# A change to a kernel

A Trainium2 kernel in raw Bass. Each change is traced through the code before it is run; then its result is given, and at the end why.

## The inputs

From the reference program:

~~~python
D_MODEL = 1024
BATCH = 1
SEQ = 1024
DEPTH = 1
DEC_BATCH = 8
DEC_SEQ = 1
PAST_LEN = 8192
PAGE_SIZE = 128
D_ATTN = D_MODEL // 2
D_CONV = D_MODEL // 2
N_HEADS = 8
HEAD_DIM = D_ATTN // N_HEADS
N_KV_HEADS = N_HEADS
N_IDX_HEADS = 8
IDX_DIM = 64
TOPK_MAX = 256
CONV_W = 31
N_BUCKETS = 32
MAX_DISTANCE = 128
Q_BLOCK = 128
EPS = 1e-6
D_IN_PROJ = 2 * D_ATTN + 2 * N_KV_HEADS * HEAD_DIM + N_IDX_HEADS * IDX_DIM + IDX_DIM + N_IDX_HEADS + 3 * D_CONV
kernel_name = "hymba_dsa_conformer_decode_step"
_drawn_inputs = setup_inputs
def setup_inputs(seed: int = 0) -> dict:
    key = jax.random.key(seed)
    ks = jax.random.split(key, 20)
    n_pages = PAST_LEN // PAGE_SIZE
    n_phys = (DEC_BATCH * n_pages * 5) // 4
    nrm = jax.random.normal
    f32 = jnp.float32
    x_prompt = nrm(ks[0], (BATCH, SEQ, D_MODEL), f32)
    x_sample = nrm(ks[1], (DEC_BATCH, DEC_SEQ, D_MODEL), f32)
    cache_k = nrm(ks[2], (DEPTH, n_phys, PAGE_SIZE, N_KV_HEADS, HEAD_DIM), f32)
    cache_v = nrm(ks[3], (DEPTH, n_phys, PAGE_SIZE, N_KV_HEADS, HEAD_DIM), f32)
    cache_k_idx = nrm(ks[4], (DEPTH, n_phys, PAGE_SIZE, IDX_DIM), f32)
    state_conv = 0.5 * nrm(ks[5], (DEPTH, DEC_BATCH, CONV_W - 1, D_CONV), f32)
    page_table = jax.random.permutation(ks[6], n_phys)[:DEC_BATCH * n_pages].reshape(DEC_BATCH, n_pages).astype(jnp.int32)
    rel_bias = 0.5 * nrm(ks[7], (N_BUCKETS, N_HEADS), f32)
    norm_g = 1.0 + 0.05 * nrm(ks[8], (DEPTH, D_MODEL), f32)
    w_in = nrm(ks[9], (DEPTH, D_MODEL, D_IN_PROJ), f32) * (D_MODEL ** -0.5)
    q_norm_g = 1.0 + 0.05 * nrm(ks[10], (DEPTH, HEAD_DIM), f32)
    k_norm_g = 1.0 + 0.05 * nrm(ks[11], (DEPTH, HEAD_DIM), f32)
    dw_w = nrm(ks[12], (DEPTH, CONV_W, D_CONV), f32) * (CONV_W ** -0.5)
    dw_b = 0.02 * nrm(ks[13], (DEPTH, D_CONV), f32)
    ln_g = 1.0 + 0.05 * nrm(ks[14], (DEPTH, D_CONV), f32)
    ln_b = 0.02 * nrm(ks[15], (DEPTH, D_CONV), f32)
    w_out = nrm(ks[16], (DEPTH, D_ATTN + D_CONV, D_MODEL), f32) * ((D_ATTN + D_CONV) ** -0.5)
    return {'x_prompt': x_prompt, 'x_sample': x_sample, 'cache_k': cache_k, 'cache_v': cache_v,
            'cache_k_idx': cache_k_idx, 'state_conv': state_conv, 'page_table': page_table,
            'rel_bias': rel_bias, 'norm_g': norm_g, 'w_in': w_in, 'q_norm_g': q_norm_g,
            'k_norm_g': k_norm_g, 'dw_w': dw_w, 'dw_b': dw_b, 'ln_g': ln_g, 'ln_b': ln_b,
            'w_out': w_out}
def setup_inputs(seed=0):
    import zlib
    import numpy as np
    out = dict(_drawn_inputs(seed))
    spreads = {}
    factors = {'rel_bias': 3.054, 'q_norm_g': 8.0, 'dw_b': 5.588, 'ln_g': 3.714, 'ln_b': 8.0}
    for name, (base, spread) in spreads.items():
        noise = np.random.default_rng([zlib.crc32(name.encode()), seed]).standard_normal(out[name].shape)
        drawn = base * np.exp(spread * noise) if base else spread * noise
        out[name] = jnp.asarray(drawn.astype(out[name].dtype))
    for name, factor in factors.items():
        out[name] = (out[name] * factor).astype(out[name].dtype)
    return out
~~~

## The kernel

This version passes the check below. Parts that the changes do not touch are left out, as marked.

~~~python
import concourse.bass as bass
from concourse import mybir
F32 = mybir.dt.float32
BF16 = mybir.dt.bfloat16
U16 = mybir.dt.uint16
U32 = mybir.dt.uint32
I32 = mybir.dt.int32
ALU = mybir.AluOpType
ACT = mybir.ActivationFunctionType
AXX = mybir.AxisListType.X
P = 128
D = 1024
KC = D // P
SEQ = 1024
NT = SEQ // P
NB = 8
ROWS = SEQ + NB
H = 8
HD = 64
DA = H * HD
TOPK = 256
PAST = 8192
PAGE = 128
# ... lines 24 to 26 left out
CW = 31
NBK = 32
NEG = -3.0e38
MASKED = -1.0e30
EPS = 1e-6
BAND = 2 * P
FW = 3 * P
# ... lines 34 to 40 stand in the diff
    n = np.arange(0, PAST + 1)
    nf = np.maximum(n, 1).astype(np.float32)
    large = 16 + (np.log(nf / np.float32(16)) / np.float32(math.log(8.0)) * np.float32(16)).astype(np.int32)
    b = np.where(n < 16, n, np.minimum(large, NBK - 1))
    return b, [int(np.argmax(b >= m)) for m in range(NBK)]
def constants():
# ... lines 47 to 78 left out
    new = np.zeros((P, P))
# ... lines 80 to 93 left out
class PsumPlan:
# ... lines 95 to 101 left out
        before = [(self.ds[u], self.n[u]) for u in self.units if self.n[u] and self.units[u] & self.units[unit]]
# ... lines 103 to 105 left out
    def full(self, tag):
        u, n = self.at[tag]
        return self.fs[u], n
    def drained(self, tag):
        u, n = self.at[tag]
        return self.ds[u], n
    def fill_sem(self, tag):
        return self.fs[self.at[tag][0]]
    def drain_sem(self, tag):
        return self.ds[self.at[tag][0]]
def build(nc, offs, x_prompt, x_sample, cache_k, cache_v, cache_ki, state_conv, page_table, rel_bias, norm_g,
# ... lines 117 to 119 left out
    zs = nc.dram_tensor("decode_q", [NB, 512], F32, kind="Internal").ap()
    scd = nc.dram_tensor("decode_scores", [NB * PAST], F32, kind="Internal").ap()
# ... lines 122 to 132 left out
    def sb(name, shape, dt, off=None):
        return nc.alloc_sbuf_tensor_at(name, shape, dt, offset=region(nbytes(shape, dt)) if off is None else off)
    rXT = region(KC * ROWS * 4)
# ... lines 136 to 138 left out
    rQI = region(4 * SEQ * 4)
    rGC = region(4 * SEQ * 4)
# ... lines 141 to 144 left out
    rKV = region(8256)
# ... lines 146 to 150 left out
    sgj = sb("sgj", [P, 3, SEQ], BF16, rQK)
    qT = sb("qT", [P, 4, SEQ], F32, rQK)
    meq = sb("meq", [P, SEQ], BF16, rQK + 13408)
    lnsq = sb("lnsq", [P, 4, SEQ], F32, rQK)[:, :, 512:SEQ]
    kT = sb("kT", [P, 4, SEQ], F32, rQK + 16384)
# ... lines 156 to 162 stand in the diff
    Qb = sb("Qb", [P, 4, 2, 4, 8], F32, rGC + 12288)
    Wb = sb("Wb", [P, 4, 4, 4], F32, rGC + 13312)
    wrep = sb("wrep", [NB, 16, 8], F32, rGC + 13568)
    rows34 = sb("rows34", [CW + 3, 512], F32, rGC + 14080)
    kiS = sb("kiS", [NB, HD], F32, rGC + 16128)
# ... lines 168 to 173 stand in the diff
    product = sb("product", [P, 2, SEQ], F32, rV)
    sc16 = [sb("sc16a", [16, 32, 2, 16], F32, rKV), sb("sc16b", [16, 32, 2, 16], F32, rV + 8192)]
    uT = sb("uT", [P, 4, CW - 1 + SEQ], F32, rU)
    conv = uT[:, :, CW - 1:CW - 1 + SEQ]
# ... lines 178 to 182 left out
    zN = sb("zN", [P, 2, 512], F32, rKV)
    nsq = sb("nsq", [P, 512], F32, rKV + 4096)
    ulast = sb("ulast", [CW - 1, 512], F32, rKV)
    unew = sb("unew", [NB, 512], F32, rKV + 4096)
    xs = sb("xs", [NB, D], F32, rKV)
    eqm = sb("eqm", [P, SEQ], BF16, rKV)
# ... lines 189 to 195 stand in the diff
    OH = sb("OH", [P, 2, TOPK], F32, rQK + 6240)
    OA = sb("OA", [P, TOPK], F32, rQK + 8288)
    iota = sb("iota", [P, TOPK], F32, rQK + 9312)
    rbB = sb("rbB", [P, NBK, H], F32, rQK + 10336)
# ... lines 200 to 218 stand in the diff
        kat[0] += (nbytes(shape, dt) + 31) // 32 * 32
        assert kat[0] <= rKI + SEQ * 4
# ... lines 221 to 226 stand in the diff
    Cc = sb("Cc", [P, NC], F32)
    def const(k, rows=P):
        a, n = offs[k]
        return Cc[0:rows, a:a + n]
    ident = const("ident")
# ... lines 232 to 241 left out
    sT = sb("sT", [P, 4, 4, NB], F32)
# ... lines 243 to 264 left out
    dsc = sb("dsc", [P, 8], F32)
# ... lines 266 to 269 left out
    isn8 = sk("isn8", [P, 8, 8], F32)
    s64 = sk("s64", [64, 24], F32)
    pn8 = sk("pn8", [NB, 24], F32)
    mixS = sk("mixS", [P, 8, NB], F32)
    cS = sk("cS", [P, 4, NB], F32)
    cSq = sk("cSq", [P, 4, NB], F32)
    rS = sk("rS", [P, 2, NB], F32)
# ... lines 277 to 282 stand in the diff
        a = sum((j + 1) * P for j in range(2, i))
        return SC[:, a:a + (i + 1) * P]
    ps = nc.alloc_psum_tensor("ps", [P, 8, 512], F32)
    units = {f"b{i}": {i} for i in range(8)}
    units["SA"] = {0, 1}
    units["SB"] = {2, 3}
    plan = PsumPlan(nc, units)
    bank = {u: min(b) for u, b in units.items()}
    def pt(tag):
        return ps[:, bank[plan.at[tag][0]], :]
    def pair_of(tag, n):
        b = bank[plan.at[tag][0]]
        return ps[:, b:b + 2, :].rearrange("p b n -> p (b n)")[:, 0:n]
    sem = nc.alloc_semaphore
# ... lines 297 to 309 left out
    srow_done = sem("srow_done")
    srow_out = sem("srow_out")
# ... lines 312 to 328 left out
    qz_ready = sem("qz_ready")
    relu_used = sem("relu_used")
    causal_done = sem("causal_done")
    masks_done = sem("masks_done")
    cand_ready = sem("cand_ready")
    act_counted = sem("act_counted")
    pool_step = sem("pool_step")
# ... lines 336 to 349 left out
        "logits", "logit_max", "logits_exp", "probs", "row_masked", "row_scales", "attention_rows", "keys_used")}
    kv_in = [sem(f"kv_in{i}") for i in range(3)]
    nmx_ready = sem("nmx_ready")
# ... lines 353 to 358 stand in the diff
    lna = sem("ln_act")
    mixc_done = sem("mixc_done")
# ... lines 361 to 367 stand in the diff
    def piece_rows(m):
        a = m % 3 * THIRD
# ... lines 370 to 376 stand in the diff
    SLOT = {0: 0, 2: 1, 3: 0, 1: 2}
    NTAP = len(DVE_CHUNKS) * CW
# ... lines 379 to 390 stand in the diff
    block.__enter__()
    @block.tensor
    def _(pe):
        seen = {}
        def wait(s, v):
            if seen.get(s.name, 0) < v:
                seen[s.name] = v
                pe.wait_ge(s, v)
        def begin(tag, unit):
            for s, v in plan.take(tag, unit):
                wait(s, v)
            return pt(tag)
        def mm(out, lhsT, rhs, start=True, stop=True):
            return nc.tensor.matmul(out, lhsT, rhs, start=start, stop=stop)
        def tr(out, in_, n=P):
            return nc.tensor.transpose(out, in_, ident[0:n, 0:n])
        wait(const_in, 16)
        for t in range(NT):
            wait(x_normed, t + 1)
            for half in range(2):
# ... lines 411 to 413 left out
                last.then_inc(plan.fill_sem(("xt", t, half)), 1)
# ... lines 415 to 418 left out
        last.then_inc(plan.fill_sem(("xt", NT, 0)), 1)
# ... lines 420 to 423 left out
        last.then_inc(plan.fill_sem("chw"), 1)
        ring = [0]
        def natural(g, t):
            gi = ORDER.index(g)
            n = COLS[g][1]
            wait(w_in_sem[gi % 2], 16 * (gi // 2 + 1))
            for half in range(2 if t < NT else 1):
                wait(*plan.drained(("xt", t, half)))
            rows = P if t < NT else NB
            o = begin(("z", g, t), f"b{ring[0] % 4}")
            ring[0] += 1
            for k in range(KC):
                last = mm(o[0:rows, 0:n], xT[:, k, t * P:t * P + rows], W[:, gi % 2, k, 0:n], k == 0, k == KC - 1)
            last.then_inc(plan.fill_sem(("z", g, t)), 1)
        def transposed(g, m):
            gi = ORDER.index(g)
            wait(w_in_sem[gi % 2], 16 * (gi // 2 + 1))
            c, a = m // 3, m % 3 * THIRD
            o = begin(("zt", g, m), f"b{ring[0] % 4}")
            ring[0] += 1
            for k in range(KC):
                last = mm(o[:, 0:THIRD], W[:, gi % 2, k, c * P:(c + 1) * P], xT[:, k, a:a + THIRD], k == 0, k == KC - 1)
            last.then_inc(plan.fill_sem(("zt", g, m)), 1)
# ... lines 447 to 495 left out
        for j, m in enumerate(QI_PIECES):
# ... lines 497 to 501 left out
            if j == 5:
# ... lines 503 to 506 left out
                last.then_inc(plan.fill_sem("urow"), 1)
# ... lines 508 to 511 left out
        def weigh(n):
# ... lines 513 to 515 left out
            mm(o[0:16, :], Wb[:, n // 2].rearrange("p a b -> p (a b)"), drelu[:, n % 2, :]).then_inc(plan.fill_sem(("dw", n)), 1)
        def cached(n):
# ... lines 518 to 527 left out
            nc.tensor.matmul(ps[0:1, 6, 0:1], ident[0:1, 0:1], ident[0:1, 0:1], start=True, stop=True) \
                .then_inc(plan.fill_sem(("ds", n)), 1)
# ... lines 530 to 534 left out
        for n, (i, h) in enumerate(INDEX_STEPS):
            wait(qz_ready, n + 1)
            begin(("ix", i, h), ("SA", "SB")[n % 2])
            L = (i + 1) * P
            o = pair_of(("ix", i, h), L)
            for a in range(0, L, 512):
                b = min(a + 512, L)
                last = mm(o[:, a:b], qz[:, h % 2, n // 2 % 2, :], kiT[:, a:b])
            last.then_inc(plan.fill_sem(("ix", i, h)), 1)
            while done < cached_before(n):
                cached(done)
# ... lines 546 to 560 stand in the diff
            o = begin("eqoff", "b6")
            mm(o[:, 0:1], const("strict"), dC[:, SEG:SEG + 1]).then_inc(plan.fill_sem("eqoff"), 1)
        def chosen_before():
            wait(made["chosen_counted"], 1)
            o = begin("off", "b7")
            mm(o[:, 0:1], const("strict"), dC[:, SEG:SEG + 1]).then_inc(plan.fill_sem("off"), 1)
        def rank_row(s):
# ... lines 568 to 571 left out
            mm(o[:, :], OH[r:r + 32, b % 2, tl * P:(tl + 1) * P], dM[r:r + 32, 0:SEG]).then_inc(plan.fill_sem(("gr", s)), 1)
        def rank_pages(q):
# ... lines 574 to 578 left out
            last.then_inc(plan.fill_sem(("pages", q)), 1)
        def norm_transpose(n):
# ... lines 581 to 587 left out
            last.then_inc(plan.fill_sem(("tr", g, t)), 1)
        def mean_of(tag, c_ap, n, unit, stat):
# ... lines 590 to 592 left out
            last.then_inc(plan.fill_sem((stat, tag)), 1)
        def sl(half):
            return slice(half * 512, (half + 1) * 512)
        def row_variances(half):
# ... lines 597 to 601 left out
            last.then_inc(plan.fill_sem(("vc", half)), 1)
        def spread_rows(half):
# ... lines 604 to 608 left out
            last.then_inc(plan.fill_sem(("rs", half)), 1)
# ... lines 610 to 633 left out
            norm_transpose(n)
        tcount = [0]
# ... lines 636 to 679 stand in the diff
            for c in range(4):
                last = tr(o[:, c * width:(c + 1) * width], src[:, c * P:(c + 1) * P], n_in)
            last.then_inc(plan.fill_sem(tag), 1)
        def decode_piece(n):
            if n in (14, 15):
                small_transposes(("st", n - 14), stN[:, n - 14, :], (st_in, 32), 120, 120)
# ... lines 686 to 691 left out
            if 23 <= n < 31:
                b = n - 23
                o = begin(("qb", b), "b7")
                mm(o[:, :], ident[0:NB, b:b + 1].broadcast_to([NB, P]), zsr[:, 0, :]).then_inc(plan.fill_sem(("qb", b)), 1)
            if n == 31:
                wait(made["own_key_flags"], 1)
                o = begin("isn", "b7")
                mm(o[0:64, 0:1], isn8[:].rearrange("p a h -> p (a h)"), const("e127")).then_inc(plan.fill_sem("isn"), 1)
            if n == 32:
                wait(made["own_logit"], 1)
                o = begin("ln", "b7")
                mm(o[0:64, 0:8], const("s64", NB), pn8[:, 0:8]).then_inc(plan.fill_sem("ln"), 1)
            if n == 34:
# ... lines 705 to 708 left out
                last.then_inc(plan.fill_sem("lt"), 1)
            if n == 38:
# ... lines 711 to 714 left out
                last.then_inc(plan.fill_sem("pT"), 1)
            if n == 39:
                o = begin("pn", "b7")
                mm(o[0:NB, 0:8], const("s64t", 64), s64[:, 8:16]).then_inc(plan.fill_sem("pn"), 1)
            if 41 <= n < 49:
# ... lines 720 to 722 left out
                for tl in range(2):
                    s = 16 + 2 * b + tl
                    wait(kv_in[s % 3], 16 * (s // 3 + 1))
                    last = mm(o[0:NB, :], Pn[:, tl, b * 8:b * 8 + 8], KVr[:, s % 3, :], tl == 0, tl == 1)
                last.then_inc(plan.fill_sem(("pv", b)), 1)
            if 42 <= n < 50:
# ... lines 729 to 733 left out
                if b == NB - 1:
                    last.then_inc(plan.fill_sem("att"), 1)
            if n == 52:
                small_transposes("mixa", zsr[:, 2, :], (made["attention_rows"], 1), NB, NB)
        wo = W[:].rearrange("p a k n -> p (a k n)").rearrange("p (k n) -> p k n", n=D)
        def project(u, k, unit):
            t, half = Y[u]
            rows = P if t < NT else NB
# ... lines 742 to 748 stand in the diff
            elif k < 4:
                m = qT[:, k, t * P:(t + 1) * P]
            else:
                m = conv[:, k - 4, t * P:(t + 1) * P]
# ... lines 753 to 774 stand in the diff
    def _(act):
        def copy(out, in_, tag, scale=1.0, func=ACT.Copy):
            act.wait_ge(*plan.full(tag))
            nc.scalar.activation(out, in_, func, scale=scale).then_inc(plan.drain_sem(tag), 1)
        def x_out(t):
            for half in range(2):
                copy(xT[:, 4 * half:4 * half + 4, t * P:(t + 1) * P], pt(("xt", t, half)).rearrange("p (k n) -> p k n", k=4), ("xt", t, half))
# ... lines 782 to 797 left out
        for t in range(NT + 1):
            tag = ("z", "kw", t)
            act.wait_ge(*plan.full(tag))
            if t < NT:
                nc.scalar.activation(kiN[:, t], pt(tag)[:, 0:HD].unsqueeze(1).broadcast_to([P, 2, HD]), ACT.Copy)
                nc.scalar.activation(wI[:, t, :], pt(tag)[:, HD:HD + 8], ACT.Copy, scale=8 ** -0.5).then_inc(plan.drain_sem(tag), 1)
            else:
                nc.scalar.activation(kiS[:, :], pt(tag)[0:NB, 0:HD], ACT.Copy)
                nc.scalar.activation(wS[:, :], pt(tag)[0:NB, HD:HD + 8], ACT.Copy, scale=8 ** -0.5).then_inc(plan.drain_sem(tag), 1)
# ... lines 807 to 809 left out
        for h in range(H):
            copy(tprow[:, h, :], pt(("tp", h))[:, 0:FW], ("tp", h))
        def sample_row(g, func):
# ... lines 813 to 820 stand in the diff
            act.wait_ge(*plan.drained(tag))
            nc.scalar.activation(ss[0:NB, 15:16], ss[0:NB, 14:15], ACT.Copy).then_inc(srow_done, 1)
# ... lines 823 to 832 left out
        def piece_out(g, m, dst, sdst, func):
            a, n = piece_rows(m)
            tag = ("zt", g, m)
            if n < THIRD:
                act.wait_ge(*plan.full(tag))
                nc.scalar.activation(sdst[:, m // 3, :], pt(tag)[:, n:THIRD], func)
            copy(dst, pt(tag)[:, 0:n], tag, func=func)
        tap_next = [0]
        def products(k):
            c = POOL_CHUNK
            for j in range(tap_next[0], min(CW, tap_next[0] + k)):
# ... lines 844 to 852 left out
                if j == 0:
                    nc.scalar.activation(ctmp[:, SLOT[c], :], src, ACT.Identity, scale=chw[:, c, 0:1], bias=chw[:, c, CW:CW + 1]).then_inc(product_ready, 1)
                else:
                    nc.scalar.activation(product[:, j % 2, :], src, ACT.Copy, scale=chw[:, c, j:j + 1]).then_inc(product_ready, 1)
# ... lines 857 to 885 left out
        def scores_out(n):
# ... lines 887 to 889 left out
            nc.scalar.activation(sc16[n // 2 % 2][:, :, n % 2, :], pt(("dw", n))[0:16, :].rearrange("p (j c) -> p c j", c=32),
                                 ACT.Copy).then_inc(plan.drain_sem(("dw", n)), 1)
        def cached_out(n):
# ... lines 893 to 895 left out
            nc.scalar.activation(drelu[:, n % 2, :], pt(("ds", n)), ACT.Relu, scale=HD ** -0.5).then_inc(drelu_done, 1)
            act.wait_ge(drelu_done, n + 1)
            nc.scalar.activation(ss[0:NB, 15:16], ss[0:NB, 14:15], ACT.Copy).then_inc(plan.drain_sem(("ds", n)), 1)
# ... lines 899 to 902 left out
        def index_query(n):
            i, h = INDEX_STEPS[n]
            r = 64 * (h % 2)
            if n >= 4:
                act.wait_ge(*plan.full(("ix",) + INDEX_STEPS[n - 4]))
            nc.scalar.activation(qz[r:r + 64, h % 2, n // 2 % 2, :], qiT[r:r + 64, h // 2, i * P:(i + 1) * P], ACT.Copy).then_inc(qz_ready, 1)
        done = 0
        act.wait_ge(pool_step, 1)
        for m in QI_PIECES[-4:]:
            act.wait_ge(*plan.drained(("zt", "qi", m)))
# ... lines 913 to 915 left out
        for n, (i, h) in enumerate(INDEX_STEPS):
            tag = ("ix", i, h)
            L = (i + 1) * P
# ... lines 919 to 921 left out
            nc.scalar.activation(relu[:, n % 2, 0:L], pair_of(tag, L), ACT.Relu, scale=HD ** -0.5).then_inc(plan.drain_sem(tag), 1)
# ... lines 923 to 929 left out
        def evacuate(g, m):
            if g == "v":
                if m == 0:
                    act.wait_ge(relu_used, len(INDEX_STEPS))
                    act.wait_ge(scd_out[1], 128)
                if m == NT:
                    sample_row(g, ACT.Copy)
# ... lines 937 to 951 stand in the diff
            for j, i in enumerate((7, 6, 2)):
                s = sc(i)
                last = nc.scalar.activation(sgj[:, j, 0:s.shape[1]], s, ACT.Sign, bias=candn[:, j:j + 1].bitcast(F32),
# ... lines 955 to 962 left out
        def norm_out(n):
            g, t = NORMED[n]
            if t < NT:
                dst = kT if g == "k" else qT
                if n == NT + 1:
                    act.wait_ge(made["key_bias"], 1)
                    act.wait_ge(masks_done, 1)
                if n == NT + 5:
                    act.wait_ge(*plan.full(("vc", 1)))
                copy(dst[:, :, t * P:(t + 1) * P], pt(("tr", g, t)).rearrange("p (c n) -> p c n", c=4), ("tr", g, t),
                     scale=1.0 if g == "k" else HD ** -0.5)
# ... lines 974 to 1001 left out
            norm_out(n)
        def exps(n):
# ... lines 1004 to 1024 stand in the diff
            if n in (15, 16):
                half = n - 15
                copy(stT[:, :, half * 120:(half + 1) * 120], pt(("st", half))[:, 0:480].rearrange("p (c r) -> p c r", c=4), ("st", half))
            if n == 20:
                squares(2, cS, cSq)
            if n == 23:
                silus(2, cS)
            if n == 36:
                act.wait_ge(made["logit_max"], 1)
                nc.scalar.activation(LT[:, :], LT[:, :], ACT.Exp, bias=s64[:, 3:4], accum_out=s64[:, 4:5]).then_inc(made["logits_exp"], 1)
# ... lines 1035 to 1042 stand in the diff
                exps(n)
# ... lines 1044 to 1050 stand in the diff
        vec = nc.vector
        def link(ins):
            steps[0] += 1
            ins.then_inc(chain_s, 1)
            v.wait_ge(chain_s, steps[0])
# ... lines 1056 to 1085 left out
        vec.tensor_copy(wrep[:], wS[:, :].unsqueeze(1).broadcast_to([NB, 16, 8])).then_inc(wb_ready, 1)
# ... lines 1087 to 1143 left out
        for n, (i, h) in enumerate(INDEX_STEPS):
            L = (i + 1) * P
# ... lines 1146 to 1212 left out
        def mask(j):
            s = rows[j]
            L = s.shape[1]
# ... lines 1216 to 1354 left out
        def decode_piece(n):
# ... lines 1356 to 1401 left out
            if n == 32:
                v.wait_ge(*plan.full("ln"))
                v.wait_ge(*plan.drained("isn"))
                vec.tensor_tensor(s64[:, 16:24], pt("ln")[0:64, 0:8], const("i64h", 64), ALU.mult).then_inc(plan.drain_sem("ln"), 1)
# ... lines 1406 to 1408 left out
            if n == 34:
                v.wait_ge(*plan.full("lt"))
                vec.tensor_copy(LT[:, :], pt("lt")[0:64, 0:TOPK]).then_inc(plan.drain_sem("lt"), 1)
# ... lines 1412 to 1424 left out
            if n == 40:
                v.wait_ge(*plan.full("pn"))
                vec.tensor_copy(pn8[:, 8:16], pt("pn")[0:NB, 0:8]).then_inc(plan.drain_sem("pn"), 1)
# ... lines 1428 to 1430 left out
            if 41 <= n < 49:
# ... lines 1432 to 1436 left out
                vec.tensor_tensor(mk[:, b % 2, :].rearrange("p (h d) -> p h d", h=H), pt(("pv", b))[0:NB, :].rearrange("p (h d) -> p h d", h=H), hm,
                                  ALU.mult).then_inc(plan.drain_sem(("pv", b)), 1)
                v.wait_ge(*plan.drained(("pv", b)))
                vec.memset(dsc[:, 4:5], 0.0).then_inc(made["row_masked"], 1)
            if n == 50:
                v.wait_ge(*plan.full("att"))
                vec.tensor_tensor(zsr[:, 2, :], zsr[:, 2, :], pt("att")[0:NB, :], ALU.add).then_inc(plan.drain_sem("att"), 1)
                v.wait_ge(*plan.drained("att"))
                vec.memset(dsc[:, 7:8], 0.0).then_inc(made["attention_rows"], 1)
            if n == 53:
# ... lines 1447 to 1461 stand in the diff
            vec.tensor_tensor(c_ap, c_ap, pt(("rs", half)).unsqueeze(1).broadcast_to([P, 4, 512]), ALU.mult) \
                .then_inc(plan.drain_sem(("rs", half)), 1)
            v.wait_ge(*plan.drained(("rs", half)))
            vec.memset(dsc[:, 6:7], 0.0).then_inc(lnn, 1)
        def residual(u):
            t, half = Y[u]
# ... lines 1468 to 1474 stand in the diff
        v.wait_ge(zn_out[1], zn_stored(17))
        v.wait_ge(tp_in, 16)
        for n, (i, h) in enumerate(STEPS):
# ... lines 1478 to 1485 stand in the diff
            link(vec.tensor_tensor(s[:, L - bw:L], s[:, L - bw:L], TP[:, h, BAND - bw:BAND], ALU.add))
# ... lines 1487 to 1493 stand in the diff
            if n < 2:
                scale_rows(n)
            if n in (4, 6):
                half = (n - 4) // 2
                gate(half, half_of(conv, half), half_of(gcT, half), half_of(conv, half))
# ... lines 1499 to 1505 stand in the diff
    @block.gpsimd
    def _(g):
        pool = nc.gpsimd
        pool.memset(qz[:].rearrange("p a b n -> p (a b n)"), 0.0).then_inc(pool_step, 1)
# ... lines 1510 to 1538 left out
        for m in range(PIECES):
# ... lines 1540 to 1542 left out
            g.wait_ge(*plan.drained(("zt", "glua", m)))
            g.wait_ge(*plan.drained(("zt", "glub", m)))
# ... lines 1545 to 1549 left out
        g.wait_ge(u_done, PIECES)
# ... lines 1551 to 1553 left out
        pool.memset(cmask, 0.0).then_inc(pool_step, 1)
        g.wait_ge(pool_step, 2)
        pool.affine_select(out=cmask[:, P:2 * P], in_=cmask[:, P:2 * P], compare_op=ALU.is_ge, fill=MASKED, base=0,
                           pattern=[[-1, P]], channel_multiplier=1).then_inc(pool_step, 1)
        for i in range(2, NT):
            g.wait_ge(relu_used, (i - 1) * H)
# ... lines 1560 to 1568 stand in the diff
            if s == 0:
                g.wait_ge(made["cache_rows"], 1)
                for k in range(2):
                    g.wait_ge(zn_out[k], zn_stored(16 + k))
                    g.wait_ge(*plan.full(("tr", "q", NT - 2 + k)))
            if 3 <= s < 19:
                g.wait_ge(made["keys_used"], s - 2)
            elif s >= 19:
                g.wait_ge(*plan.full(("pv", (s - 19) // 2)))
# ... lines 1578 to 1599 stand in the diff
        def keep(dst, src):
            sp.dma_start(dst, src).then_inc(store, 16)
            nstore[0] += 1
        for t in range(2):
            sp.dma_start(xn[:, t, :], x_prompt[0, t * P:(t + 1) * P, :]).then_inc(x_in[t], 16)
        sp.dma_start(gB[:, :], norm_g[0:1, :].broadcast_to([P, D])).then_inc(small_in, 16)
        sp.dma_start(rb[:, :], rel_bias).then_inc(small_in, 16)
        sp.dma_start(gqB[:, 0, :], kg[0:1, :].broadcast_to([P, HD])).then_inc(small_in, 16)
        sp.dma_start(gqB[:, 1, :], qg[0:1, :].broadcast_to([P, HD])).then_inc(small_in, 16)
# ... lines 1609 to 1611 left out
        for t in range(2, NT):
            sp.dma_start(xn[:, t, :], x_prompt[0, t * P:(t + 1) * P, :]).then_inc(x_in[t], 16)
        sp.dma_start(xs[:, :], x_sample[:, 0, :]).then_inc(x_in[NT], 16)
        for j, src in enumerate((dw_w[0], dw_b, ln_g, ln_b)):
            dst = rows34[0:CW, :] if j == 0 else rows34[CW + j - 1:CW + j, :]
            sp.dma_start(dst, src).then_inc(chan_in, 16)
        def load_w(gi):
            g = ORDER[gi]
            a, n = COLS[g]
            if gi >= 2:
                before = ORDER[gi - 2]
                sp.wait_ge(*plan.full(("zt", before, QI_PIECES[-1] if before == "qi" else PIECES - 1) if before in TRANSPOSED else ("z", before, NT)))
# ... lines 1624 to 1628 left out
        sp.dma_start(rb0[:, :], rel_bias[0:1, :].broadcast_to([NB, H])).then_inc(own_bias_in, 16)
# ... lines 1630 to 1645 left out
        for n in range(1, 8, 2):
# ... lines 1647 to 1649 left out
            for pb in range(4):
                row = 2 * pair + pb // 2
                dst = bass.AP(scd.tensor, row * PAST + (pb % 2) * 32 * PAGE, [[16, 4], [64, 64], [1, 16]])
                sp.dma_start(dst, sc16[pair % 2][4 * pb:4 * pb + 4].rearrange("p c f j -> p (c f) j")).then_inc(scd_out[pair % 2], 16)
# ... lines 1654 to 1660 left out
        sp.wait_ge(srow_done, 2)
        sp.dma_start(v_s[0, :, 0].rearrange("b h d -> b (h d)"), srow[:, :]).then_inc(srow_out, 16)
# ... lines 1663 to 1665 left out
        sp.dma_start(iota[:, :], consts[:, offs["iota"][0]:offs["iota"][0] + TOPK]).then_inc(sel_in, 16)
        sp.dma_start(rbB[:].rearrange("p m h -> p (m h)"), rel_bias.rearrange("m h -> (m h)").unsqueeze(0).broadcast_to([P, NBK * H])).then_inc(sel_in, 16)
        load_w(8)
        for n, (g, t) in enumerate(NORMED):
            if g == "k" or t == NT:
                sp.wait_ge(zn_ready, n + 1)
                src = zN[0:P if t < NT else NB, n % 2, :]
                if t < NT:
                    dst = k_p[0, 0, t * P:(t + 1) * P].rearrange("t h d -> t (h d)")
                elif g == "k":
                    dst = k_s[0, :, 0].rearrange("b h d -> b (h d)")
                else:
                    dst = zs
                sp.dma_start(dst, src).then_inc(zn_out[n % 2], 16)
# ... lines 1680 to 1684 left out
        sp.wait_ge(srow_out, 16)
# ... lines 1686 to 1688 left out
        for half in range(2):
            sp.dma_start(stN[:, half, :], state_conv[0, 4 * half:4 * half + 4].rearrange("b w c -> (b w) c")).then_inc(st_in, 16)
        sp.wait_ge(at_ready, 2)
        def load_again(u):
# ... lines 1693 to 1701 stand in the diff
            cs = slice(half * 512, (half + 1) * 512)
# ... lines 1703 to 1709 stand in the diff
        for k in range(2):
            sp.wait_ge(y_out[k], 16 * (len(Y) // 2))
        sp.wait_ge(store, 16 * nstore[0])
    block.__exit__(None, None, None)
INS = ["x_prompt", "x_sample", "cache_k", "cache_v", "cache_k_idx", "state_conv", "page_table", "rel_bias", "norm_g", "w_in",
# ... lines 1715 to 1735 left out
~~~

## The check

Each version is built for the chip and then run in the instruction-level simulator with its race detector on. The run must end, and the outputs must be finite and agree with the reference within bounds. A version can fail by a data race, a semaphore race, a deadlock, NaN or inf, wrong values, a read of memory that it has not written, or a refusal by the build. The simulator fills memory that was never written with NaN and refuses most reads of bytes that still belong to an earlier tile.

## Change 1, to the kernel above

~~~diff
--- before.py
+++ after.py
@@ -34,7 +34,7 @@
 COLS = {"q": (0, 512), "k": (512, 512), "v": (1024, 512), "ga": (1536, 512), "qi": (2048, 512),
         "kw": (2560, 72), "glua": (2632, 512), "glub": (3144, 512), "gc": (3656, 512)}
 ORDER = ["kw", "glub", "glua", "qi", "v", "ga", "gc", "k", "q"]
-TRANSPOSED = {"qi", "glub", "glua", "gc"}
+TRANSPOSED = {"qi", "glub", "glua", "ga", "gc"}
 def bucket_edges():
     import math
     import numpy as np
@@ -156,7 +156,7 @@
     V = sb("V", [P, NT, 512], F32, rV)
     qiT = sb("qiT", [P, 4, SEQ], F32, rQI)
     glua_r = sb("glua_r", [P, 2, 512], F32, rV + 12288)
-    GA = sb("GA", [P, NT, 512], F32, rQI)
+    gaT = sb("gaT", [P, 4, SEQ], F32, rQI)
     gB = sb("gB", [P, D], F32, rGC)
     kiN = sb("kiN", [P, NT, 2, HD], F32, rGC + 4096)
     drelu = sb("drelu", [P, 2, 512], F32, rGC + 8192)
@@ -168,6 +168,9 @@
     ctmp = sb("ctmp", [P, 3, SEQ], F32, rGC)
     gcT = sb("gcT", [P, 4, SEQ], F32, rGC)
     zsr = sb("zsr", [NB, 4, 512], F32, rGC)
+    stN = sb("stN", [120, 2, 512], F32, rGC + 8192)
+    mk = sb("mk", [NB, 2, 512], F32, rGC + 8192)
+    stT = sb("stT", [P, 4, 240], F32, rGC + 12288)
     tprow = sb("tprow", [P, H, FW], F32, rV)
     sqj = sb("sqj", [P, D], F32, rV + 12288)
     relu = sb("relu", [P, 2, 1024], F32, rV)
@@ -189,7 +192,6 @@
     junk = sb("junk", [P, SEQ], BF16, rKV + 4096)
     srow = sb("srow", [NB, 512], F32, rKV + 6176)
     KVr = sb("KVr", [P, 3, 512], F32, rKV)
-    attn = sb("attn", [P, 512], F32, rKV + 6144)
     dE = sb("dE", [P, SEG + 1], F32, rQK)
     dC = sb("dC", [P, SEG + 1], F32, rQK + 2080)
     dM = sb("dM", [P, SEG + 1], F32, rQK + 4160)
@@ -200,19 +202,12 @@
     ge = sb("ge", [P, 16, NBK + 1], F32, rQK)
     ohb = sb("ohb", [P, 16, NBK], F32, rQK + 2144)
     pv3 = sb("pv3", [P, 16, NBK], F32, rQK + 11360)
-    Pm01 = sb("Pm01", [P, 2, 1024], F32, rXT)
-    PTs = sb("PTs", [P, 2, 1024], F32, rXT + 8192)
-    DT = rXT + 16384
-    stN = sb("stN", [120, 2, 512], F32, DT)
-    stT = sb("stT", [P, 4, 240], F32, DT + 4096)
-    stP = sb("stP", [P, 240], F32, DT + 7936)
-    prod = sb("prod", [P, 512], F32, DT + 8896)
-    LG = sb("LG", [P, 2, NB, H], F32, DT + 10944)
-    LT = sb("LT", [64, TOPK], F32, DT + 11456)
-    Pn = sb("Pn", [P, 2, 64], F32, DT + 7936)
-    Pm2 = sb("Pm2", [P, 1024], F32, DT + 12480)
-    Pm = [Pm01[:, 0, :], Pm01[:, 1, :], Pm2[:, :]]
-    mk = sb("mk", [NB, 2, 512], F32, DT)
+    Pm = sb("Pm", [P, 3, 1024], F32, rXT)
+    PTs = sb("PTs", [P, 4, 1024], F32, rXT + 12288)
+    prod = sb("prod", [P, 512], F32, rXT + 28672)
+    stP = sb("stP", [P, 240], F32, rXT + 30720)
+    Pn = sb("Pn", [P, 2, 64], F32, rXT + 30720)
+    LG = sb("LG", [P, 2, NB, H], F32, rXT + 31680)
     kat = [rKI]
     def sk(name, shape, dt):
         o = kat[0]
@@ -221,6 +216,7 @@
         return sb(name, shape, dt, o)
     rQZ = region(4 * P * 4)
     qz = sb("qz", [P, 2, 2, P], F32, rQZ)
+    resid = [sb("resid0", [P, 512], F32, rQZ), sb("resid1", [P, 512], F32, rKV + 6144)]
     mcum = sb("mcum", [P, SEQ], U16, rQZ)
     SD = sb("SD", [P, SEG + 1], F32)
     NC = offs["selnew"][0]
@@ -277,6 +273,7 @@
     sums = sk("sums", [P, NT * H], F32)
     mx = sk("mx", [P, 4, 2], F32)
     rs8 = sk("rs8", [P, 8], F32)
+    LT = sk("LT", [64, TOPK], F32)
     cmask = SC[:, 4224:4480]
     assert at[0] <= nc.sbuf_usable_end, (at[0], nc.sbuf_usable_end)
     def sc(i):
@@ -353,6 +350,7 @@
     exp_done = sem("exp_done")
     pv_done = sem("pv_done")
     at_ready = sem("at_ready")
+    row_sums = sem("row_sums")
     lnc = sem("ln_centered")
     lnq = sem("ln_squared")
     lnn = sem("ln_normed")
@@ -361,7 +359,7 @@
     x_again = [sem(f"x_again{i}") for i in range(2)]
     y_out = [sem(f"y_out{i}") for i in range(2)]
     NORMED = [(g, t) for g in ("k", "q") for t in range(NT + 1)]
-    ROW_GROUPS = ["qi", "v", "ga"]
+    ROW_GROUPS = ["qi", "v"]
     THIRD = ROWS // 3
     PIECES = 12
     QI_PIECES = [2, 5, 8, 11, 0, 1, 3, 4, 6, 7, 9, 10]
@@ -370,7 +368,7 @@
         return a, min(THIRD, SEQ - a)
     STEPS = [(i, h) for i in range(NT) for h in range(H)]
     INDEX_STEPS = [(i, h) for i in range(2, NT) for h in range(H)]
-    DURING_SEARCH = [("v", m) for m in range(9)] + [("ga", m) for m in range(9)] + [("gc", m) for m in range(PIECES)]
+    DURING_SEARCH = [("v", m) for m in range(9)] + [("ga", m) for m in range(PIECES)] + [("gc", m) for m in range(PIECES)]
     BITS = 31
     DVE_CHUNKS = [0, 2, 3]
     POOL_CHUNK = 1
@@ -379,12 +377,11 @@
     Y = [(t, half) for t in [0, 1, NT] + list(range(2, NT)) for half in range(2)]
     YEARLY = 4
     Y_FROM, Y_RATE = 16, 2
-    Y_ADD = [max(22, Y_FROM + (8 * u + 7) // Y_RATE + 1) for u in range(YEARLY)]
-    GATHER_AT = [11] * 3 + [24 + (s - 3) // 2 for s in range(3, 19)] + [42 + (s - 19) // 2 for s in range(19, 32)]
+    Y_ADD = [max(22, Y_FROM + (8 * u + 7) // Y_RATE) for u in range(YEARLY)]
     def cached_before(n):
         return min(8, (n + 1) // 5)
     def evacuated_after(r):
-        return min(len(DURING_SEARCH), (r + 1) * 9 // 10)
+        return min(len(DURING_SEARCH), (r + 1) * 33 // 32)
     def zn_stored(n):
         return 16 * sum(1 for j in range(n % 2, n + 1, 2) if NORMED[j][0] == "k" or NORMED[j][1] == NT)
     block = nc.Block()
@@ -546,15 +543,9 @@
                 done += 1
         for t in range(NT + 1):
             natural("v", t)
-        for t in range(NT + 1):
-            natural("ga", t)
-        transposed("gc", 0)
-        wait(srow_done, 3)
-        o = begin("gaT", "b7")
-        for c in range(4):
-            last = tr(o[:, c * NB:(c + 1) * NB], srow[:, c * P:(c + 1) * P], NB)
-        last.then_inc(plan.fill_sem("gaT"), 1)
-        for m in range(1, PIECES):
+        for m in range(PIECES):
+            transposed("ga", m)
+        for m in range(PIECES):
             transposed("gc", m)
         def equal_before():
             wait(made["equals_counted"], 1)
@@ -636,44 +627,52 @@
         def t_unit():
             tcount[0] += 1
             return f"b{4 + tcount[0] % 2}"
-        def scores(n):
-            i, h = STEPS[n]
-            wait(qz_ready, len(INDEX_STEPS) + n + 1)
-            begin(("S", n), (("b0", "b2") if i < 4 else ("SA", "SB"))[n % 2])
+        def scores(p):
+            i, h = STEPS[2 * p]
+            wait(*plan.drained(("tr", "k", i)))
+            wait(*plan.drained(("tr", "q", i)))
+            units_ = ("b0", "b2") if i < 4 else ("SA", "SB")
             L = (i + 1) * P
-            o = pair_of(("S", n), L)
+            for e in range(2):
+                begin(("S", 2 * p + e), units_[e])
+            o = [pair_of(("S", 2 * p + e), L) for e in range(2)]
             for a in range(0, L, 512):
                 b = min(a + 512, L)
-                last = mm(o[:, a:b], qz[:, h % 2, n // 2 % 2, :], kT[:, h // 2, a:b])
-            last.then_inc(plan.fill_sem(("S", n)), 1)
-        def probs_transpose(n):
+                for e in range(2):
+                    r = slice(64 * e, 64 * e + 64)
+                    last = mm(o[e][:, a:b], qT[r, h // 2, i * P:(i + 1) * P], kT[r, h // 2, a:b])
+                    if b == L:
+                        last.then_inc(plan.fill_sem(("S", 2 * p + e)), 1)
+        def probs_transpose(n, grp):
             i, h = STEPS[n]
             wait(exp_done, n + 1)
-            for grp in range(0, i + 1, 4):
-                o = begin(("pt", n, grp), t_unit())
-                for kb in range(grp, min(grp + 4, i + 1)):
-                    last = tr(o[:, (kb - grp) * P:(kb - grp + 1) * P], Pm[n % 3][:, kb * P:(kb + 1) * P])
-                last.then_inc(plan.fill_sem(("pt", n, grp)), 1)
-        def values(n):
-            i, h = STEPS[n]
+            o = begin(("pt", n, grp), t_unit())
+            for kb in range(grp, min(grp + 4, i + 1)):
+                last = tr(o[:, (kb - grp) * P:(kb - grp + 1) * P], Pm[:, n % 3, kb * P:(kb + 1) * P])
+            last.then_inc(plan.fill_sem(("pt", n, grp)), 1)
+        def values(p):
+            i, h = STEPS[2 * p]
             if h == 0:
                 begin(("o", i), "b6")
-            o = pt(("o", i))
-            for grp in range(0, i + 1, 4):
-                wait(*plan.drained(("pt", n, grp)))
+            o = pt(("o", i))[:, h // 2 * P:(h // 2 + 1) * P]
             for kb in range(i + 1):
-                last = mm(o[:, h * HD:(h + 1) * HD], PTs[:, n % 2, kb * P:(kb + 1) * P], V[:, kb, h * HD:(h + 1) * HD],
-                          kb == 0, kb == i)
-            if h == H - 1:
+                for e in range(2):
+                    n = 2 * p + e
+                    if kb % 4 == 0:
+                        wait(*plan.drained(("pt", n, kb)))
+                    last = mm(o[64 * e:64 * e + 64, :], V[:, kb, (h + e) * HD:(h + e + 1) * HD], PTs[:, n % 4, kb * P:(kb + 1) * P],
+                              kb == 0, kb == i)
+            if h == H - 2:
                 last.then_inc(plan.fill_sem(("o", i)), 1)
             else:
                 last.then_inc(pv_done, 1)
-        def mix_transpose(i):
-            wait(at_ready, i + 1)
-            o = begin(("mt", i), t_unit())
-            for c in range(4):
-                last = tr(o[:, c * P:(c + 1) * P], attn[:, c * P:(c + 1) * P])
-            last.then_inc(plan.fill_sem(("mt", i)), 1)
+        def spread_sums(i):
+            wait(row_sums, i + 1)
+            o = begin(("rr", i), t_unit())
+            for h in range(H):
+                r = 64 * (h % 2)
+                last = mm(o[r:r + 64, h // 2 * P:(h // 2 + 1) * P], rs8[:, h:h + 1].broadcast_to([P, HD]), ident)
+            last.then_inc(plan.fill_sem(("rr", i)), 1)
         def small_transposes(tag, src, sem_v, n_in, width):
             wait(*sem_v)
             o = begin(tag, "b7")
@@ -742,7 +741,7 @@
             if k == 0:
                 wait(wout_in, 16)
                 wait(mixc_done, 3 if t == NT else 2)
-                wait(*plan.drained("mixa" if t == NT else ("mt", t)))
+                wait(*(plan.drained("mixa") if t == NT else (at_ready, t + 1)))
                 begin(("y", u), unit)
             if t == NT:
                 m = mixS[:, k, :]
@@ -753,22 +752,24 @@
             last = mm(pt(("y", u))[0:rows, :], m, wo[:, k, sl(half)], k == 0, k == KC - 1)
             if k == KC - 1:
                 last.then_inc(plan.fill_sem(("y", u)), 1)
-        for n in range(len(STEPS) + 3):
-            if n < len(STEPS):
-                scores(n)
-            if 2 <= n <= len(STEPS) + 1:
-                probs_transpose(n - 2)
-            if n >= 3:
-                values(n - 3)
-            if n % H == 5 and n > H:
-                mix_transpose(n // H - 1)
-            decode_piece(n)
-            for q in range(Y_RATE * (n - Y_FROM), Y_RATE * (n - Y_FROM + 1)):
-                if 0 <= q < KC * YEARLY:
-                    project(q // KC, q % KC, f"b{1 + 2 * (q // KC % 2)}")
+        PAIRS = len(STEPS) // 2
+        for p in range(PAIRS + 2):
+            if p < PAIRS:
+                scores(p)
+            if 1 <= p <= PAIRS:
+                for n in (2 * p - 2, 2 * p - 1):
+                    for grp in range(0, STEPS[n][0] + 1, 4):
+                        probs_transpose(n, grp)
+            if p >= 2:
+                values(p - 2)
+            for n in (2 * p, 2 * p + 1):
+                decode_piece(n)
+                for q in range(Y_RATE * (n - Y_FROM), Y_RATE * (n - Y_FROM + 1)):
+                    if 0 <= q < KC * YEARLY:
+                        project(q // KC, q % KC, f"b{1 + 2 * (q // KC % 2)}")
+            if p % 4 == 1 and p > 4:
+                spread_sums(p // 4 - 1)
         for u in range(YEARLY, len(Y)):
-            if Y[u] == (NT - 1, 0):
-                mix_transpose(NT - 1)
             for k in range(KC):
                 project(u, k, f"b{u % 4}")
     @block.scalar
@@ -813,8 +814,6 @@
             j = ROW_GROUPS.index(g)
             if j == 1:
                 act.wait_ge(snew_ready, 1)
-            if j == 2:
-                act.wait_ge(srow_out, 16)
             tag = ("z", g, NT)
             act.wait_ge(*plan.full(tag))
             nc.scalar.activation(srow[:, :], pt(tag)[0:NB, :], func).then_inc(plan.drain_sem(tag), 1)
@@ -937,15 +936,11 @@
                 else:
                     copy(V[:, m, :], pt(("z", g, m)), ("z", g, m))
             if g == "ga":
-                if m == NT:
-                    sample_row(g, ACT.Silu)
-                else:
-                    copy(GA[:, m, :], pt(("z", g, m)), ("z", g, m), func=ACT.Silu)
+                a, n = piece_rows(m)
+                piece_out(g, m, gaT[:, m // 3, a:a + n], sT[:, 2], ACT.Silu)
             if g == "gc":
                 a, n = piece_rows(m)
                 piece_out(g, m, gcT[:, m // 3, a:a + n], sT[:, 3], ACT.Silu)
-                if m == 0:
-                    copy(sT[:, 2].rearrange("p c b -> p (c b)"), pt("gaT")[:, 0:4 * NB], "gaT")
         ev = 0
         for r in range(BITS + 1):
             act.wait_ge(cand_ready, r + 1)
@@ -1004,21 +999,19 @@
             i, h = STEPS[n]
             L = (i + 1) * P
             act.wait_ge(nmx_ready, n + 1)
-            nc.scalar.activation(Pm[n % 3][:, 0:L], Pm[n % 3][:, 0:L], ACT.Exp, bias=mx[:, n % 4, 1:2],
+            nc.scalar.activation(Pm[:, n % 3, 0:L], Pm[:, n % 3, 0:L], ACT.Exp, bias=mx[:, n % 4, 1:2],
                                  accum_out=sums[:, n:n + 1]).then_inc(exp_done, 1)
         def probs_out(n):
             i, h = STEPS[n]
             for grp in range(0, i + 1, 4):
                 w = min(4, i + 1 - grp) * P
-                if n >= 2:
-                    j = n - 2
-                    if j % H == H - 1:
-                        act.wait_ge(*plan.full(("o", j // H)))
+                if n >= 4:
+                    p = n // 2 - 2
+                    if p % 4 == 3:
+                        act.wait_ge(*plan.full(("o", p // 4)))
                     else:
-                        act.wait_ge(pv_done, j - j // H + 1)
-                copy(PTs[:, n % 2, grp * P:grp * P + w], pt(("pt", n, grp))[:, 0:w], ("pt", n, grp))
-        def mix_out(i):
-            copy(qT[:, :, i * P:(i + 1) * P], pt(("mt", i)).rearrange("p (c n) -> p c n", c=4), ("mt", i))
+                        act.wait_ge(pv_done, p - p // 4 + 1)
+                copy(PTs[:, n % 4, grp * P:grp * P + w], pt(("pt", n, grp))[:, 0:w], ("pt", n, grp))
         def flat(x):
             return x[:].rearrange("p c b -> p (c b)")
         def decode_piece(n):
@@ -1035,8 +1028,6 @@
             if n == 39:
                 copy(flat(Pn), pt("pT")[:, 0:P], "pT")
         for n in range(len(STEPS) + 2):
-            if n % H == 6 and n > H:
-                mix_out(n // H - 1)
             if n >= 2:
                 probs_out(n - 2)
             if n < len(STEPS):
@@ -1044,7 +1035,6 @@
             if 2 <= n < 4:
                 silus(n - 2, half_of(n - 2))
             decode_piece(n)
-        mix_out(NT - 1)
     @block.vector
     def _(v):
         steps = [0]
@@ -1447,15 +1437,18 @@
                 v.wait_ge(*plan.full("mixa"))
                 vec.tensor_tensor(mixS[:, 0:4, :].rearrange("p c b -> p (c b)"), pt("mixa")[:, 0:32], sT[:, 2].rearrange("p c b -> p (c b)"),
                                   ALU.mult).then_inc(plan.drain_sem("mixa"), 1)
+        def invert_sums(i):
+            v.wait_ge(exp_done, (i + 1) * H)
+            vec.reciprocal(rs8[:], sums[:, i * H:(i + 1) * H]).then_inc(row_sums, 1)
         def attn_out(i):
-            link(vec.reciprocal(rs8[:], sums[:, i * H:(i + 1) * H]))
+            g = gaT[:, :, i * P:(i + 1) * P]
+            v.wait_ge(*plan.full(("rr", i)))
+            vec.tensor_tensor(g, g, pt(("rr", i)).rearrange("p (c n) -> p c n", c=4), ALU.mult).then_inc(plan.drain_sem(("rr", i)), 1)
             v.wait_ge(*plan.full(("o", i)))
-            if i >= 1:
-                v.wait_ge(*plan.full(("mt", i - 1)))
-            vec.tensor_tensor(attn[:].rearrange("p (h d) -> p h d", h=H), pt(("o", i)).rearrange("p (h d) -> p h d", h=H),
-                              rs8[:].unsqueeze(2).broadcast_to([P, H, HD]), ALU.mult).then_inc(plan.drain_sem(("o", i)), 1)
+            v.wait_ge(*plan.drained(("rr", i)))
+            vec.tensor_tensor(qT[:, :, i * P:(i + 1) * P], g, pt(("o", i)).rearrange("p (c n) -> p c n", c=4), ALU.mult).then_inc(plan.drain_sem(("o", i)), 1)
             v.wait_ge(*plan.drained(("o", i)))
-            vec.tensor_tensor(attn[:], attn[:], GA[:, i, :], ALU.mult).then_inc(at_ready, 1)
+            vec.memset(dsc[:, 3:4], 0.0).then_inc(at_ready, 1)
         def scale_rows(half):
             c_ap = half_of(conv, half)
             v.wait_ge(*plan.full(("rs", half)))
@@ -1468,7 +1461,7 @@
             r = P if t < NT else NB
             v.wait_ge(x_again[u % 2], 16 * (u // 2 + 1))
             v.wait_ge(*plan.full(("y", u)))
-            vec.tensor_tensor(GA[0:r, u % 2, :], GA[0:r, u % 2, :], pt(("y", u))[0:r, :], ALU.add).then_inc(plan.drain_sem(("y", u)), 1)
+            vec.tensor_tensor(resid[u % 2][0:r, :], resid[u % 2][0:r, :], pt(("y", u))[0:r, :], ALU.add).then_inc(plan.drain_sem(("y", u)), 1)
         for m in range(PIECES - 4, PIECES):
             v.wait_ge(*plan.drained(("zt", "gc", m)))
         v.wait_ge(zn_out[0], zn_stored(16))
@@ -1478,8 +1471,9 @@
             L = (i + 1) * P
             bw = min(BAND, L)
             m = sc(i) if i >= 2 else (cmask[:, P:2 * P] if i == 0 else cmask)
-            if h == 3 and i >= 1:
-                v.wait_ge(exp_done, i * H)
+            if h == 2 and i >= 1:
+                invert_sums(i - 1)
+            if h == 4 and i >= 1:
                 attn_out(i - 1)
             v.wait_ge(*plan.full(("S", n)))
             s = pair_of(("S", n), L)
@@ -1487,7 +1481,7 @@
             if n >= 3:
                 i3 = STEPS[n - 3][0]
                 v.wait_ge(*plan.full(("pt", n - 3, i3 // 4 * 4)))
-            vec.tensor_tensor_reduce(out=Pm[n % 3][:, 0:L], in0=s, in1=m, scale=1.0, scalar=-3.0e38, op0=ALU.add, op1=ALU.max,
+            vec.tensor_tensor_reduce(out=Pm[:, n % 3, 0:L], in0=s, in1=m, scale=1.0, scalar=-3.0e38, op0=ALU.add, op1=ALU.max,
                                      accum_out=mx[:, n % 4, 0:1]).then_inc(plan.drain_sem(("S", n)), 1)
             v.wait_ge(*plan.drained(("S", n)))
             vec.tensor_scalar(mx[:, n % 4, 1:2], mx[:, n % 4, 0:1], -1.0, None, ALU.mult).then_inc(nmx_ready, 1)
@@ -1499,7 +1493,7 @@
             decode_piece(n)
             if n in Y_ADD:
                 residual(Y_ADD.index(n))
-        v.wait_ge(exp_done, len(STEPS))
+        invert_sums(NT - 1)
         attn_out(NT - 1)
         for u in range(YEARLY, len(Y)):
             residual(u)
@@ -1560,9 +1554,6 @@
             d = sc(i)[:, i * P:(i + 1) * P]
             pool.affine_select(out=d, in_=d, compare_op=ALU.is_ge, fill=NEG, base=0, pattern=[[-1, P]],
                                channel_multiplier=1).then_inc(causal_done, 1)
-        g.wait_ge(masks_done, 1)
-        pool.memset(qz[:].rearrange("p a b n -> p (a b n)"), 0.0).then_inc(pool_step, 1)
-        g.wait_ge(pool_step, 4)
         def gather(s):
             src = cache_k if s < 16 else cache_v
             col = (s % 2) * 8 + (s % 16) // 2
@@ -1578,22 +1569,8 @@
             pool.indirect_dma_start(out=KVr[:, s % 3, :], out_offset=None, in_=src.rearrange("a n k h d -> (a n k) (h d)"),
                                     in_offset=bass.IndirectOffsetOnAxis(ap=idx[:, col:col + 1], axis=0),
                                     bounds_check=NPHYS * PAGE - 1, oob_is_err=False).then_inc(kv_in[s % 3], 16)
-        gathered = 0
-        for n, (i, h) in enumerate(STEPS):
-            r = 64 * (h % 2)
-            if h == 0:
-                g.wait_ge(*plan.drained(("tr", "q", i)))
-            if n >= 4:
-                g.wait_ge(*plan.full(("S", n - 4)))
-            pool.tensor_copy(qz[r:r + 64, h % 2, n // 2 % 2, :], qT[r:r + 64, h // 2, i * P:(i + 1) * P]).then_inc(qz_ready, 1)
-            new = [s for s in range(gathered, 32) if GATHER_AT[s] <= n]
-            if new:
-                g.wait_ge(qz_ready, len(INDEX_STEPS) + n + 1)
-            for s in new:
-                gather(s)
-            for s in new:
-                g.wait_ge(kv_in[s % 3], 16 * (s // 3 + 1))
-            gathered += len(new)
+        for s in range(32):
+            gather(s)
     @block.sync
     def _(sp):
         nstore = [0]
@@ -1693,9 +1670,9 @@
             t, half = Y[u]
             cs = slice(half * 512, (half + 1) * 512)
             if t == NT:
-                sp.dma_start(GA[0:NB, u % 2, :], x_sample[:, 0, cs]).then_inc(x_again[u % 2], 16)
+                sp.dma_start(resid[u % 2][0:NB, :], x_sample[:, 0, cs]).then_inc(x_again[u % 2], 16)
             else:
-                sp.dma_start(GA[:, u % 2, :], x_prompt[0, t * P:(t + 1) * P, cs]).then_inc(x_again[u % 2], 16)
+                sp.dma_start(resid[u % 2][:, :], x_prompt[0, t * P:(t + 1) * P, cs]).then_inc(x_again[u % 2], 16)
         load_again(0)
         load_again(1)
         for u, (t, half) in enumerate(Y):
@@ -1703,7 +1680,7 @@
             sp.wait_ge(*plan.drained(("y", u)))
             r = P if t < NT else NB
             dst = y_p[0, t * P:(t + 1) * P, cs] if t < NT else y_s[:, 0, cs]
-            sp.dma_start(dst, GA[0:r, u % 2, :]).then_inc(y_out[u % 2], 16)
+            sp.dma_start(dst, resid[u % 2][0:r, :]).then_inc(y_out[u % 2], 16)
             if u + 2 < len(Y):
                 sp.wait_ge(y_out[u % 2], 16 * (u // 2 + 1))
                 load_again(u + 2)
~~~

### Trace

1. The hunks in order:
 - `TRANSPOSED` gains `ga`, and `GA` becomes `gaT` in rQI.
 - `stN`, `mk`, `stT` move into rGC; `attn` goes.
 - Pm, PTs (now 4 slots), prod, stP, Pn, LG are relaid over rXT; `LT` goes to the `sk` area.
 - `resid` lies in rQZ and rKV+6144.
 - New `row_sums`; `ROW_GROUPS` loses ga; `DURING_SEARCH`, `Y_ADD` and `evacuated_after` change; `GATHER_AT` goes.
 - PE: `ga` transposed, scores in pairs straight from qT, values transposed, `spread_sums` for `mix_transpose`.
 - ACT: gaT evacuation, PTs waits, no `mix_out`.
 - DVE: `invert_sums`, new `attn_out`, residual into `resid`.
 - Pool: qz copies go, gathers run straight.
 - SP: `resid` DMAs.

2. Space. rXT is 8*1032*4 = 33024 bytes. Pm 0..12288, PTs 12288..28672, prod to 30720, stP to 31680, LG 31680..32192: it fits, and Pn lies over stP as before. In rGC, zsr ends at 8192, stN and mk at 12288, stT at 16128 of 16384. resid0 is 2048 bytes in a 2048-byte region. resid1 ends at 8192 of 8256, and KVr ends at 6144. LT adds 1024 bytes under the rKI assert; with the printed `sk` tiles this is about 2368 of 4096, but further tiles are left out, so the total cannot be formed.

3. ga evacuation. Items are 9+12+12 = 33. `(r+1)*33//32` gives 1 at r=0, 31 at r=30, 33 at r=31, so all leave. For m%3==2, a=688 and n=336; columns 336:344 go to `sT[:, 2][:, m//3, :]`, eight samples. Does ACT overwrite live qiT? Item v,0 waits `relu_used` for all index steps and ACT itself reads qiT for qz, so it is dead. `load_w(7)` picks the tag ("zt","ga",11) through TRANSPOSED, which exists. srow is now used twice only, and the v_s store waits `srow_done` 2.

4. Scores. out = qT[r].T @ kT[r], both operands on partitions 64e..64e+63, K=64. Row tiles write different banks: b0 and b2 for i<4, {0,1} and {2,3} later. The Trainium skill's PSUM page warns of collisions when different row tiles write one bank; here they never share one. PE waits the drains of tr k and tr q for each i, cumulatively over earlier i. The fill increment comes only at b == L: for i=7, on the 512..1024 chunk.

5. Values. Output is [64 d, 128 q] at partitions 64e, columns h//2*128: channel h*64+d, the layout of qT, gaT and wo chunks. Do interleaved `start` flags of e=0 and e=1 in b6 clear each other? The Trainium skill's PSUM page has the flag act per bank and 32-partition quadrant; e=0 uses quadrants 0,1 and e=1 uses 2,3. The next pair's start clears bits of finished columns only and leaves their data.

6. PTs slots. n=4 waits pair 0: `pv_done` 1. n=10 waits pair 3: full of ("o",0). n=12 waits pair 4: 4-1+1 = 4, the fourth increment, as pair 3 gives none. n=63 waits pair 29: 29-7+1 = 23; pairs 0..29 less seven o-pairs make 23. Pm slot n%3 still waits the last group of pt n-3.

7. PE cycles. At p, transposes 2p-2 and 2p-1 need exps up to 2p-1, hence S issued at p-1. With two groups each, the third transpose reuses a unit drained by `probs_out(2p-2)`, which needs values(p-3), issued at p-1. For block i, `begin(("o", i))` comes at p=4i+2 and needs o(i-1) drained by DVE at n=8i+4. DVE gets there with S(8i+3) and pt(8i), both from p=4i+1. Its rr(i-1) comes from `spread_sums` at p=4i+1, whose `row_sums` comes at DVE n=8i+2 before the S wait. rr holds b4 or b5 until attn_out, which needs nothing later. The last is p=33: 33//4-1 = 7, with `invert_sums(7)` after the DVE loop. No cycle.

8. Rate of y. Y_ADD is 22, 23, 27, 31. y1 ends at q=15, n=23; y2 at q=23, n=27; y3 at q=31, n=31. DVE adds after `decode_piece(n)`, while PE projects after its own `decode_piece(n)` in the same pair, before scores(p+1). SA at n=32 needs y2 drained (27) and SB y3 (31): met. y2 and y3 need at_ready 2, given at DVE n=20, while PE asks at n=24. SP's `at_ready` 2 precedes x_again, needed at 22.

9. attn_out. spread_sums gives out[m,n] = rs8[n,h], constant over partitions, matching o's columns. g is multiplied in place, then the drained rr is waited before g is read. Each op has one PSUM input. Are qT block i's readers done? DVE has passed full S(8(i+1)+3). rs8's next write follows full rr of the earlier i. dsc[:,3:4] is only a carrier in the printed lines; other uses are left out.

10. Gathers. Could two DMAs share kv_in[s%3] in flight? s=3 waits keys_used 1, after the consumer of s=0 waited its arrival. s=18 waits 16 (slot held 15). s=19 waits pv0, which read 16 and 17; s=23 waits pv2, which read 20; s=31 waits pv6, which read 28. pv(b) needs s=17+2b, which needs pv(b-1). No cycle. At s=0, zN is released by `zn_out` and by full tr q 6 and 7. The per-DMA waits that were dropped are covered by consumption.

11. qz. The removed Pool memset, copies and `masks_done` wait served only qz. rQZ is next written by SP after at_ready 2, long after mcum's masking on DVE.

12. stN in rGC lies over gcT until the gates at n=4 and 6. The DMA's guards are partly left out (1680-1688); zsr, also over gcT and presumably loaded there, would need the same release. Nothing printed contradicts it, as n=14 comes after n=6. stT is written by ACT only after stN's transposes, and mk at n≥41.

13. resid1 over srow: SP waits srow_out 16 before `load_again`. xT under PTs and LG is last read by the k and q projections, before any S on the PE queue.

14. Forecast: no certain fault appears. The riskiest new access is stN landing over gcT, ordered by SP waits only partly in view; next is o's unit cycle, closed by attn_out at h == 4. A pass is likely.

Verdict before the run: it passes the check (chance of passing: 80 in 100).

### Result

The version passed the check. It also gave the right result on a Trainium2 chip.

## Why change 1 passed

A near version deadlocked:

~~~text
DeadlockException: Deadlock detected!
simulate(): machine quiescent with 25 timeline(s) still parked — deadlock:
  Core 0: DVE waits for PE, PE waits for DVE.
  Core 0: DVE is stuck at I-7363 (TensorTensor, kernel.py:1480): psum_full_SA (Sem108) is 24 and must be >= 25. PE I-2175 (Matmult, kernel.py:401) would add 1, but comes 2 instructions after I-2173, where PE is stuck; 15 more instructions would add to it.
  Core 0: PE is stuck at I-2173 (Matmult, kernel.py:401): psum_drained_b3 (Sem113) is 29 and must be >= 30. DVE I-7377 (TensorTensor, kernel.py:1464) would add 1, but comes 9 instructions after I-7363, where DVE is stuck; 3 more instructions would add to it.
[cut]
~~~

From that version to this one:

~~~diff
--- before.py
+++ after.py
@@ -378,5 +378,5 @@
     YEARLY = 4
     Y_FROM, Y_RATE = 16, 2
-    Y_ADD = [max(22, Y_FROM + (8 * u + 7) // Y_RATE + 1) for u in range(YEARLY)]
+    Y_ADD = [max(22, Y_FROM + (8 * u + 7) // Y_RATE) for u in range(YEARLY)]
     def cached_before(n):
         return min(8, (n + 1) // 5)
~~~

The tightest place is the PE `scores` of pair 16. It now runs `begin(("S", 2 * p + e), units_[e])` for both units before the first matmul, so S(32) also needs SB, banks 2 and 3. Early projections use `f"b{1 + 2 * (q // KC % 2)}"`: y2 sits in b1, y3 in b3. Y3's last matmul is q = 31, issued at n = 31. DVE must therefore drain y3 before it waits for S(32).

`Y_ADD = [max(22, Y_FROM + (8 * u + 7) // Y_RATE) ...]` gives 22, 23, 27, 31. `residual(3)` runs at the end of step 31, and the loop stays open.

The near version's `+ 1` gives 22, 24, 28, 32. DVE at step 32 first waits for S(32). The 24 even index steps brought `psum_full_SA` to 24, and S(32) is the 25th fill. PE is stuck on `psum_drained_b3`, 29 of 30, two instructions before the matmul that would fill SA. The missing drain is a TensorTensor nine instructions behind the stuck DVE one, which is `residual(3)`.

The deciding rule comes from the code and the message: on in-order queues, a unit must be drained before the step whose scores wait for it. The run on the chip also gave the right result.

The trace in hindsight. The forecast was right. Step 8 decided it: "SA at n=32 needs y2 drained (27) and SB y3 (31): met" is the condition that the near version broke with 32. It did not spell out that both `begin` calls precede the first matmul, which is why 32 is already too late, and step 14 did not rank this place among the riskiest.



Steps 2, 9 and 12 rested partly on left-out lines: the rest of the `sk` area, other uses of `dsc[:, 3:4]`, and the guards on stN and zsr over gcT. The pass settles these doubts for this version.

To carry over. When paired work takes both PSUM units before its first matmul, recount at which step each earlier tenant of either unit is drained. That drain must precede, on the draining engine's queue, its wait for the pair's first result.
